# A change to a kernel

A Trainium2 kernel in raw Bass. Each change is traced through the code before it is run; then its result is given, and at the end why.

## The inputs

From the reference program:

~~~python
D_MODEL = 2048
BATCH = 1
SEQ = 128
DEPTH = 1
DEC_BATCH = 1
DEC_SEQ = 512
PAST_LEN = 128
GRID_W = 64
D_RNN = 1024
RNN_BLOCKS = 8
RNN_BS = D_RNN // RNN_BLOCKS
CONV_W = 4
CONV_LEFT = 2
LRU_C = 8.0
N_HEADS = 8
HD = 64
VD = 2 * HD
QK_W = N_HEADS * 2 * HD
ATT_W = N_HEADS * VD
Q_BLOCK = 128
ROPE_BASE = 10000.0
ROPE_AXIS_DIM = HD // 2
N_EXPERTS = 16
D_EXPERT = 1024
EC_FACTOR = 2
EPS = 1e-6
IN_COLS = 2 * D_RNN + 2 * QK_W + ATT_W + 2 * D_MODEL
SPLITS = (D_RNN, 2 * D_RNN, 2 * D_RNN + QK_W, 2 * D_RNN + 2 * QK_W, 2 * D_RNN + 2 * QK_W + ATT_W)
kernel_name = 'hybrid_diffusion_rglru_diffattn_ec'
~~~

The reference program's inputs, by name, type and shape:

~~~text
x_prompt: float32 [1, 128, 2048]
x_sample: float32 [1, 512, 2048]
cache_k: float32 [1, 1, 128, 8, 128]
cache_v: float32 [1, 1, 128, 8, 128]
state_rnn: float32 [1, 1, 2, 1024]
c: float32 [1, 2048]
c_ctx: float32 [2048]
w_mod: float32 [1, 2048, 12288]
b_mod: float32 [1, 12288]
g_pre1: float32 [1, 2048]
g_post1: float32 [1, 2048]
g_pre2: float32 [1, 2048]
g_post2: float32 [1, 2048]
w_in: float32 [1, 2048, 9216]
conv_w: float32 [1, 4, 1024]
conv_b: float32 [1, 1024]
lru_wr: float32 [1, 2, 8, 128, 128]
lru_br: float32 [1, 2, 1024]
lru_wi: float32 [1, 2, 8, 128, 128]
lru_bi: float32 [1, 2, 1024]
lru_lam: float32 [1, 2, 1024]
lam_q1: float32 [1, 64]
lam_k1: float32 [1, 64]
lam_q2: float32 [1, 64]
lam_k2: float32 [1, 64]
g_sub: float32 [1, 128]
w_a_out: float32 [1, 1024, 2048]
w_b_out: float32 [1, 1024, 2048]
w_o: float32 [1, 2048, 2048]
w_router: float32 [1, 2048, 16]
w_e_gate: float32 [1, 16, 2048, 1024]
w_e_up: float32 [1, 16, 2048, 1024]
w_e_down: float32 [1, 16, 1024, 2048]
~~~

## The kernel

This version passes the check below. Parts that the changes do not touch are left out, as marked.

~~~python
from contextlib import ExitStack
import numpy as np
import concourse.bass as bass
from concourse import mybir
F32 = mybir.dt.float32
F32R = mybir.dt.float32r
U32 = mybir.dt.uint32
ALU = mybir.AluOpType
ACT = mybir.ActivationFunctionType
AX = mybir.AxisListType
P = 128
D = 2048
N_LAT, N_CTX = 512, 128
N_TOK = N_LAT + N_CTX
TT = N_TOK // P
HALF = N_TOK // 2
KT = D // P
D_RNN = 1024
NB = D_RNN // P
NH, HD = 8, 64
PAST = 128
NKEY = PAST + N_LAT
NE = 16
D_EXP = 1024
CAP_LAT, CAP_CTX = 2 * N_LAT // NE, 2 * N_CTX // NE
CAP = CAP_LAT + CAP_CTX
EPS = 1e-6
ATT_SCALE = HD ** -0.5
LAM_INIT = 0.2
GRID_W = 64
V_COL, GATE_COL = 4096, 5120
NRAW = 4
NHL = 2
INC = 32
NEH = 3
NSLOT = 8
UNITS = 24
QUADS = [8, 2, 8, 8, 4, 8, NE * 6]
Q_MOD, Q_V, Q_IN, Q_GATE, Q_AB, Q_O, Q_EXP = (sum(QUADS[:i]) for i in range(7))
CW, CB, BR, BI, LAM_, H0, NEG = 0, 4, 5, 7, 9, 11, 13
NPRM = 15
N_PAR = 13
PER_HEAD = 48
# ... lines 44 to 50 stand in the diff
ORDER = (4, 2, 3, 0, 1)
XS_GROUPS = (slice(0, 6), slice(6, 12), slice(12, 16))
def rope_tables():
    pos = np.arange(N_LAT)
    row, col = (pos // GRID_W).astype(np.float32), (pos % GRID_W).astype(np.float32)
    axis = HD // 2
    inv = (np.float32(10000.0) ** (-np.arange(0, axis, 2, dtype=np.float32) / np.float32(axis))).astype(np.float32)
    ang = np.concatenate([row[:, None] * inv, col[:, None] * inv], axis=-1).astype(np.float32)
    f = np.arange(P) % (HD // 2)
    sign = np.where(np.arange(P) % HD < HD // 2, -1.0, 1.0).astype(np.float32)
    return np.stack([np.cos(ang).T[f], np.sin(ang).T[f] * sign[:, None]], axis=1).astype(np.float32)
class Own:
    def __init__(self, eng, sem):
        self.eng, self.sem, self.n, self.off = eng, sem, 0, 0
    def done(self, ins):
        ins.then_inc(self.sem, 1)
        self.n += 1
    def settle(self):
        self.eng.wait_ge(self.sem, self.n + self.off)
    def enter(self, it, per):
        self.start, self.per, self.off = self.n, per, it * per
    def leave(self, count):
        assert self.n - self.start == self.per, (self.n - self.start, self.per)
        self.n, self.off = self.start + count * self.per, 0
def trunk(nc, a, out_ctx, out_lat, out_k, out_v, out_state):
    ctx = ExitStack()
    with ctx:
        base = -(-nc.sbuf_base // 64) * 64
        top = {"at": base}
        def at(name, shape, dt, offset):
            size = int(np.prod(shape[1:])) * 4
            assert offset % 32 == 0 and offset + size <= nc.sbuf_usable_end, (name, offset, size)
            return nc.alloc_sbuf_tensor_at(name, shape, dt, offset=offset)
        def area(size):
            o = top["at"]
            top["at"] += -(-size // 64) * 64
            return o
        def sem(name):
            return ctx.enter_context(nc.semaphore(name))
        def dram(name, shape):
            return nc.dram_tensor(name, shape, F32).ap()
        UB = D * 4
        raw_at = area(NRAW * UB)
        raw = at("raw", [P, NRAW, D], F32, raw_at)
        split_at = area(NHL * UB)
        w_hi = at("w_hi", [P, NHL, D], F32R, split_at)
        w_lo = at("w_lo", [P, NHL, D], F32R, area(NHL * UB))
        ra, rb = area(KT * N_TOK * 4), area(KT * N_TOK * 4)
        hi = at("hi", [P, KT, N_TOK], F32R, ra)
        lo = at("lo", [P, KT, N_TOK], F32R, rb)
        ident = at("ident", [P, P], F32, area(P * 4))
        mean_mat = at("mean_mat", [P, P], F32, area(P * 4))
        prm_at = area(NB * NPRM * 4)
        prm_all = at("prm_all", [P, NB, NPRM], F32, prm_at)
        misc = at("misc", [P, 32], F32, area(128))
        stats = at("stats", [P, 64], F32, area(256))
        state_col = at("state_col", [P, 2 * NB], F32, area(64))
        eps_col, lam_col, gsub_col, ones_col = (misc[:, i:i + 1] for i in range(4))
        s0 = top["at"]
        s_end = nc.sbuf_usable_end
        PLACED = {}
        def place(at0, items):
            o, made = at0, {}
            for name, shape, dt in items:
                made[name] = at(name, shape, dt, o)
                PLACED[name] = o
                o += -(-int(np.prod(shape[1:])) * 4 // 64) * 64
            assert o <= s_end, (o, s_end)
# ... lines 119 to 249 left out
        pool_own, dve_own, act_own = sem("pool_own"), sem("dve_own"), sem("act_own")
        par_loaded, x_loaded = sem("par_loaded"), [sem("x_loaded0"), sem("x_loaded1")]
        S = {n: sem(n) for n in (
            "const_set", "c_loaded", "rows_turned", "cols_ready", "c_act", "c_ready", "small_dve", "small_act",
            "lam_val", "lam_spread",
            "sqrt_x", "xn_ready", "x_turned", "xt_act", "xt_dve", "b_loaded", "m_row_ready", "m_stored",
# ... lines 256 to 298 left out
        def split_hi(act, quad, j, fine=False, slot=None):
            quad, j = quad + j // NRAW, j % NRAW
            slot = j if slot is None else slot
            u = quad * NRAW + j
            act.wait_ge(raw_loaded[j], (quad + 1) * INC)
            for p in range(2 if fine else 1):
                act.wait_ge(halves_used, 2 * u + (p + 1 if fine else 2))
                s = half_of(p) if fine else slice(0, D)
                act.activation(w_hi[:, j % NHL, s], raw[:, slot, s], ACT.Copy).then_inc(hi_ready, 1 if fine else 2)
        def split_lo(dve, quad, j, fine=False, slot=None):
            quad, j = quad + j // NRAW, j % NRAW
            slot = j if slot is None else slot
            u = quad * NRAW + j
            for p in range(2 if fine else 1):
                dve.wait_ge(hi_ready, 2 * u + (p + 1 if fine else 2))
                s = half_of(p) if fine else slice(0, D)
                dve.tensor_tensor(w_lo[:, j % NHL, s], raw[:, slot, s], w_hi[:, j % NHL, s].bitcast(F32),
                                  ALU.subtract).then_inc(lo_ready, 1 if fine else 2)
# ... lines 317 to 339 left out
        def v_split_hi(act, kq, fine):
            start_loaded(act, V_AT[kq])
            for p in range(2 if fine else 1):
                act.wait_ge(halves_used, 2 * (Q_V * NRAW + kq) + 2)
                s = half_of(p) if fine else slice(0, D)
                act.activation(w_hi[:, kq % NHL, s], raw[:, kq, s], ACT.Copy).then_inc(hi_ready, 1 if fine else 2)
# ... lines 346 to 383 left out
        def _(sp):
# ... lines 385 to 398 left out
            def start_load(i, parts):
                if i >= NRAW:
                    what, n = START[i - NRAW]
                    if what == "mod":
                        sp.wait_ge(S["start_used"], n + 1)
                    else:
                        sp.wait_ge(lo_ready, 2 * NRAW + 2 * (Q_V * NRAW + n + 1))
                for dst, src in parts:
                    sp.dma_start(dst, src).then_inc(raw_loaded[i % NRAW], INC // 2)
            for i, (what, n) in enumerate(START):
                if what == "mod":
# ... lines 410 to 412 left out
            for kq in range(4):
                start_load(len(START) + kq, wide(w_in, kq, kq, V_COL + 512))
# ... lines 415 to 690 left out
                pool.wait_ge(S["h2_ready"], q + 1)
                store_h2(q)
            pool.wait_ge(S["h2_stored0"], 3 * 16)
            pool.wait_ge(S["h2_stored1"], 2 * 16)
            def gather(e):
                pool.wait_ge(S["idx_ready"], e + 1)
                plain()
                pool.indirect_dma_start(E["xs"][0:CAP, :], None, d_h2,
                                        bass.IndirectOffsetOnAxis(T["idx_e"][0:CAP, 0:1], 0)
                                        ).then_inc(S["gathered"], 16)
            def scatter(e):
                wait(pool, "ye_ready", 2 * e + 2)
                plain()
                pool.indirect_dma_start(d_f, bass.IndirectOffsetOnAxis(T["sidx"][0:CAP, 0:1], 0), E["ye"][0:CAP, :],
                                        None, compute_op=ALU.add).then_inc(S["scattered"], 16)
                stored("scattered", (e + 1) * 16, "ye_free")
            gather(0)
            with pool.Fori(0, NE - 1) as e:
                gather(e + 1)
                scatter(e)
            scatter(NE - 1)
            change(pool, 5, False)
        @block.scalar
        def _(act):
            give(act, "in_taken", "gate_taken")
            own = Own(act, act_own)
            r1 = A["rows1"]
            for dst, src in ((r1[0:16, :], a["c"][0]), (r1[16:32, :], a["c_ctx"])):
                act.dma_start(dst, src.rearrange("(r p) -> r p", p=P)).then_inc(S["c_loaded"], 16)
            act.dma_start(ident[:], a["ident"]).then_inc(S["c_loaded"], 16)
            act.wait_ge(S["const_set"], 1)
            act.activation(misc[:, 4:5], eps_col, ACT.Silu)
            act.wait_ge(S["cols_ready"], 1)
            act.activation(A["sc"][:], A["cols1"][:], ACT.Silu).then_inc(S["c_act"], 1)
            act.sem_inc(hi_ready, 2 * Q_V * NRAW)
            def load_x(t):
                src = a["x_sample"][0][t * P:(t + 1) * P, :] if t < TT - 1 else a["x_prompt"][0]
                act.dma_start(x_in[:, t, :], src).then_inc(x_loaded[t % 2], 16)
            def square(t):
                act.wait_ge(x_loaded[t % 2], (t // 2 + 1) * 16)
                own.settle()
                own.done(act.activation(A["junk0"][:], x_in[:, t, :], ACT.Square, accum_out=stats[:, t:t + 1]))
                own.settle()
                act.activation(stats[:, 8 + t:9 + t], stats[:, t:t + 1], ACT.Sqrt, bias=eps_col, scale=1.0 / D
                               ).then_inc(S["sqrt_x"], 1)
            def take_x(t):
                for kq in (0, 2):
                    act.wait_ge(S["x_turned"], 4 * t + kq + 1)
                    act.activation(xT[:, 4 * kq:4 * kq + 4, t * P:(t + 1) * P],
                                   ps[:, 4 + kq, :].rearrange("p (k n) -> p k n", k=4), ACT.Copy
                                   ).then_inc(S["xt_act"], 1)
            def tokens(k):
                for v, s in ((0, slice(0, N_LAT)), (1, slice(N_LAT, N_TOK))):
                    own.done(act.activation(xT[:, k, s], xT[:, k, s], ACT.Identity, scale=A["A1"][:, v, k:k + 1],
                                            bias=A["cols3"][:, 32 * v + k:32 * v + k + 1]))
                own.settle()
                act.activation(hi[:, k, :], xT[:, k, :], ACT.Copy).then_inc(S["tok_hi"], 1)
            def row_out(s):
                act.wait_ge(S["start_used"], 4 * s + 4)
                if s >= 2:
                    act.wait_ge(S["rows3_turned"], s - 1)
                act.activation(A["m_rows"][:, s % 2, :], ps[:, start_bank(s), :], ACT.Copy).then_inc(S["row_act"], 1)
            load_x(0)
            load_x(1)
            for t in range(TT):
                square(t)
                if t + 2 < TT:
# ... lines 758 to 772 stand in the diff
            split_hi(act, Q_V, 4)
            act.wait_ge(S["small_dve"], 1)
            act.activation(A["lams"][0:1, 2:4], A["lams"][0:1, 0:2], ACT.Exp).then_inc(S["small_act"], 1)
            act.wait_ge(S["small_dve"], 2)
            act.activation(A["sp_b"][:], A["sp_a"][:], ACT.Exp, scale=-1.0).then_inc(S["small_act"], 1)
            for kq in range(4):
                split_hi(act, Q_V + 1, kq + 1)
            def gates_hi(n):
                wait(act, "xc_ready", n + 1)
                act.activation(xc_hi[:], C["xc"][:], ACT.Copy).then_inc(S["row_act"], 1)
                act.wait_ge(S["lruw_loaded"], n * 32 + 32)
                act.activation(lw_hi[:], C["lru_w"][:], ACT.Copy).then_inc(S["row_act"], 1)
            for u in range(32):
                split_hi(act, Q_IN + u // 4, u % 4 + 1)
                if u == 31:
                    gates_hi(0)
                act.wait_ge(S["in_a_done"], u + 1)
                wait(act, "stage_free", u - 1)
                act.activation(stage[:, u % 2, 0:HALF], ps[:, 5, 0:HALF], ACT.Copy).then_inc(S["in_taken"], 1)
                act.wait_ge(halves_used, used(u + Q_IN * 4 + 1))
                act.activation(stage[:, u % 2, HALF:N_TOK], ps[:, 6, 0:HALF], ACT.Copy).then_inc(S["in_taken"], 1)
                if u % 8 == 6:
                    wait(act, "mod_used", (u // 8 + 1) * KT)
                    act.activation(acc_hi[:], mod_acc[:], ACT.Copy).then_inc(S["mod_hi"], 1)
            act.sem_inc(phase, 1)
            att = C["att"]
            def branch(k):
                brings = {0: (S["z_loaded0"], 16), 3: (S["z_loaded1"], 32), 6: (S["z_loaded1"], 48), NB: (S["z_loaded0"], 32)}
                if k == 0:
                    act.wait_ge(halves_used, used(Q_AB * 4))
                if k in brings:
                    act.wait_ge(*brings[k])
                if k == KT - 1:
                    wait(act, "o_ready", 2 * NH)
                act.activation(hi[:, k, :], z_tile(k), ACT.Copy).then_inc(S["split_in_hi"], 1)
            def ab_second_hi(p):
                act.wait_ge(raw_loaded[1], (Q_AB + 1) * INC)
                act.wait_ge(halves_used, used(Q_AB * 4))
                act.activation(w_hi[:, 1, half_of(p)], raw[:, 1, half_of(p)], ACT.Copy).then_inc(hi_ready, 1)
            def head(h, final):
                def take(j, half):
                    if half == 0:
                        act.wait_ge(S["gate_a_done"], h * 4 + j + 1)
                        wait(act, "g_stage_free", h * 4 + j - 1)
                    else:
                        act.wait_ge(halves_used, used(h * 4 + Q_GATE * 4 + j + 1))
                    act.activation(C["g_stage"][:, j % 2, half * HALF:(half + 1) * HALF], ps[:, 5 + half, 0:HALF],
                                   ACT.Copy).then_inc(S["gate_taken"], 1)
                def lru_gates(d):
                    act.wait_ge(S["lru_mm"], h * 2 + d + 1)
                    for i, dst in ((0, "lr"), (1, "li")):
                        act.activation(halves(L[f"{dst}{d}"][:]), ps[:, 2 * i:2 * i + 2, 0:HALF], ACT.Sigmoid,
                                       bias=C["prm"][:, (BR, BI)[i] + d:(BR, BI)[i] + d + 1]).then_inc(S["lru_sig"], 1)
                def lru_decay(d):
                    act.wait_ge(S["lru_sig"], h * 4 + 2 * d + 2)
                    act.activation(L[f"la{d}"][:], L[f"lr{d}"][:], ACT.Exp, scale=C["prm"][:, NEG + d:NEG + d + 1]
                                   ).then_inc(S["lru_at"], 1)
                    act.wait_ge(S["lru_at"], h * 4 + 2 * d + 1)
                    act.activation(L[f"lr{d}"][:], L[f"lr{d}"][:], ACT.Tanh, scale=C["prm"][:, LAM_ + d:LAM_ + d + 1]
                                   ).then_inc(S["lru_at"], 1)
                def lru_root(d):
                    act.wait_ge(S["lru_q"], h * 2 + d + 1)
                    act.activation(L[f"lr{d}"][:], L[f"ld{d}"][:], ACT.Sqrt).then_inc(S["lru_sqrt"], 1)
                def exps(qt):
                    act.wait_ge(S["score_max"], h * TT + qt + 1)
                    if qt == 0:
                        act.wait_ge(S["y_ready"], h + 1)
                    if qt >= 2:
# ... lines 841 to 931 left out
            def mixed_hi(x, kq, cols):
                for k in range(4 * kq, 4 * kq + 4):
                    if x is hiA and (k == 0 or k >= KT - 2):
# ... lines 935 to 1068 left out
                own.settle()
                act.activation(stats[:, 8 + t:9 + t], stats[:, t:t + 1], ACT.Sqrt, bias=eps_col, scale=1.0 / D
                               ).then_inc(S["f_sqrt"], 1)
            for t in range(TT):
                for p in range(2 if t == TT - 1 else 1):
                    wait(act, "y_done", t + p + 1)
                    s = half_of(p) if t == TT - 1 else slice(0, D)
                    dst = out_lat[0, t * P:(t + 1) * P, s] if t < TT - 1 else out_ctx[0][:, s]
                    act.dma_start(dst, Z["f"][:, t, s]).then_inc(S["y_out"], 16)
            wait(act, "state_row", 1)
            act.dma_start(out_state[0, 0].rearrange("d (b p) -> (d b) p", p=P), state_rows[:]
                          ).then_inc(S["state_stored"], 16)
            act.wait_ge(S["y_out"], (TT + 1) * 16)
            wait(act, "state_stored", 16)
        @block.vector
        def _(dve):
            give(dve, "m_row_ready", "pdT_taken", "bank_taken", "o_ready", "mix_done", "ye_ready")
            dve.sem_inc(lo_ready, 2 * NRAW + 2 * Q_V * NRAW)
            own = Own(dve, dve_own)
            TS, TTn, STT = dve.tensor_scalar, dve.tensor_tensor, dve.scalar_tensor_tensor
            dve.memset(eps_col, EPS)
            dve.memset(mean_mat[:], 1.0 / P)
            dve.memset(A["ones_row"][:], 1.0).then_inc(S["const_set"], 1)
            own.done(dve.memset(A["ones2"][:], 0.0))
            own.settle()
            own.done(dve.memset(A["ones2"][:, 0:4:3], 1.0))
            own.settle()
            dve.tensor_copy(sel[:], A["ones2"][:].rearrange("p (v m) -> p v m", v=2)).then_inc(S["const_set"], 1)
            dve.wait_ge(S["rows_turned"], 1)
            dve.tensor_copy(A["cols1"][:], ps[:, 7, 0:32]).then_inc(S["cols_ready"], 1)
            own.done(dve.memset(c2[:], 0.0))
            dve.tensor_reduce(sel2[:], ident[:].rearrange("p (q r) -> p r q", q=4)[:, 0:2, :], AX.X, ALU.add)
            own.settle()
            dve.wait_ge(S["c_act"], 1)
            dve.tensor_copy(c2[:, :, 0:2], A["sc"][:].rearrange("p (v k) -> p k v", v=2)).then_inc(S["c_ready"], 1)
            def norm_diagonal(t):
                dve.wait_ge(S["sqrt_x"], t + 1)
                own.done(dve.reciprocal(stats[:, 16 + t:17 + t], stats[:, 8 + t:9 + t]))
                own.settle()
                TS(A["diag"][:, t % 2, :], ident[:], stats[:, 16 + t:17 + t], None, ALU.mult).then_inc(S["xn_ready"], 1)
            def take_x(t):
                for kq in (1, 3):
                    dve.wait_ge(S["x_turned"], 4 * t + kq + 1)
                    dve.tensor_copy(xT[:, 4 * kq:4 * kq + 4, t * P:(t + 1) * P],
                                    ps[:, 4 + kq, :].rearrange("p (k n) -> p k n", k=4)).then_inc(S["xt_dve"], 1)
            def mod_columns(s):
                h, g = s // 2, s % 2
                bank, at0 = turn_at(s)
                dve.wait_ge(S["rows3_turned"], s + 1)
                r = ps[:, bank, at0:at0 + 8].rearrange("p (n v) -> p v n", v=2)
                n = 16 * g + 4 * h
                dst = A["cols3"][:].rearrange("p (v n) -> p v n", v=2)[:, :, n:n + 4]
                last = TTn(dst, r, A["cols_b"][:, None, 16 + n:20 + n].to_broadcast([P, 2, 4]), ALU.add)
                if g:
                    own.done(last)
                    own.settle()
                    last = STT(A["A1"][:, :, 4 * h:4 * h + 4], dst, 1.0,
                               A["cols_b"][:, None, 4 * h:4 * h + 4].to_broadcast([P, 2, 4]), ALU.add, ALU.mult)
                last.then_inc(S["a1_ready" if g else "cols_taken"], 1)
            def tokens(k):
                dve.wait_ge(S["tok_hi"], k + 1)
                TTn(lo[:, k, :], xT[:, k, :], hi[:, k, :].bitcast(F32), ALU.subtract).then_inc(S["tok_lo"], 1)
            dve.wait_ge(S["rows_turned"], 2)
            own.done(dve.tensor_copy(A["cols_b"][:], ps[:, 4, 0:48]))
            own.done(dve.tensor_copy(A["cols2"][:], ps[:, 5, 0:105]))
            own.settle()
            for t in range(TT):
# ... lines 1136 to 1143 stand in the diff
                wait(dve, "v_free", c)
                for t in range(TT):
                    if t < TT - 1:
                        dve.wait_ge(S["bank_done"], c * (TT - 1) + t + 1)
                    else:
# ... lines 1149 to 1161 stand in the diff
            dve.wait_ge(par_loaded, N_PAR * 16)
            own.done(TTn(A["lamp"][:], A["lamv"][:, 0:2, :], A["lamv"][:, 2:4, :], ALU.mult))
            own.settle()
            dve.tensor_reduce(A["lams"][0:1, 0:2], A["lamp"][:], AX.X, ALU.add).then_inc(S["small_dve"], 1)
            dve.wait_ge(S["small_act"], 1)
            own.done(TTn(A["lams"][0:1, 4:5], A["lams"][0:1, 2:3], A["lams"][0:1, 3:4], ALU.subtract))
            own.settle()
            TS(A["lams"][0:1, 5:6], A["lams"][0:1, 4:5], LAM_INIT, None, ALU.add).then_inc(S["lam_val"], 1)
            lam16, sa, sb_, sc_, sd = A["cols2"][:, 72:88], A["sp_a"][:], A["sp_b"][:], A["sp_c"][:], A["sp_d"][:]
            own.done(TS(sc_, lam16, -1.0, None, ALU.mult))
            own.settle()
            TTn(sa, lam16, sc_, ALU.max).then_inc(S["small_dve"], 1)
            dve.wait_ge(S["small_act"], 2)
            own.done(TS(sd, sb_, 2.0, None, ALU.add))
            own.settle()
            own.done(dve.reciprocal(sa, sd))
            own.settle()
            own.done(TTn(sb_, sb_, sa, ALU.mult))
            own.settle()
            own.done(TTn(sa, sb_, sb_, ALU.mult))
            own.settle()
            own.done(TS(sd, sa, 1.0 / 15, None, ALU.mult))
            own.settle()
            for n in (13, 11, 9, 7, 5, 3):
                own.done(STT(sd, sd, 1.0 / n, sa, ALU.add, ALU.mult))
                own.settle()
            own.done(STT(sd, sd, 1.0, sb_, ALU.add, ALU.mult))
            own.done(TS(sc_, sc_, 0.0, None, ALU.max))
            own.settle()
            own.done(STT(sd, sd, 2.0, sc_, ALU.mult, ALU.add))
            own.done(dve.tensor_copy(prm_all[:, :, 0:13].rearrange("p b m -> p m b"),
                                     A["cols2"][:, 0:104].rearrange("p (m b) -> p m b", b=NB)))
            own.settle()
            sdv = sd.rearrange("p (m b) -> p m b", b=NB)
            own.done(TS(prm_all[:, :, LAM_:LAM_ + 2].rearrange("p b m -> p m b"), sdv, 8.0, None, ALU.mult))
            own.done(TS(prm_all[:, :, NEG:NEG + 2].rearrange("p b m -> p m b"), sdv, -8.0, None, ALU.mult))
            own.done(TS(gsub_col, A["cols2"][:, 104:105], 1.0 - LAM_INIT, None, ALU.mult))
            take_values(0)
            for kq in range(4):
                split_lo(dve, Q_V + 1, kq + 1)
            dve.wait_ge(S["lam_spread"], 1)
            own.done(dve.tensor_copy(lam_col, ps[:, 7, 0:1]))
            take_values(1)
            def mod_tile(g, k):
                slot = k % NMOD
                per_group = (KT - slot + NMOD - 1) // NMOD
                dve.wait_ge(mod_loaded[slot], 16 * (g * per_group + k // NMOD + 1))
                if k:
                    own.settle()
                for v in range(2):
                    w, c = mod_raw[:, slot, :], A["sc"][:, v * KT + k:v * KT + k + 1]
                    if k == 0:
                        last = TS(mod_acc[:, v, :], w, c, None, ALU.mult)
                    else:
                        last = STT(mod_acc[:, v, :], w, c, mod_acc[:, v, :], ALU.mult, ALU.add)
                    if v == 0:
                        own.done(last)
                own.settle()
                last.then_inc(S["mod_used"], 1)
                wait(dve, "mod_used", g * KT + k + 1)
            def mod_low(g):
                dve.wait_ge(S["mod_hi"], g + 1)
                if g == 0:
                    dve.wait_ge(S["v_stored"], 4 * 16)
                else:
                    dve.wait_ge(S["m_stored"], g * 16)
                for v in range(2):
# ... lines 1229 to 1264 left out
            for u in range(32):
                g, n = u // 8, u % 8
                split_lo(dve, Q_IN + u // 4, u % 4 + 1)
# ... lines 1268 to 1293 left out
            def head(h, final):
                split_lo(dve, Q_GATE + h, 1)
# ... lines 1296 to 1341 left out
                split_lo(dve, Q_GATE + h, 2, slot=gate_slot(2))
# ... lines 1343 to 1386 left out
                for qt in range(1, TT):
                    row_max(qt)
                    if qt == 1:
                        split_lo(dve, Q_GATE + h, 3, slot=gate_slot(3))
# ... lines 1391 to 1397 left out
                split_lo(dve, Q_GATE + h, 4)
# ... lines 1399 to 1423 left out
            split_lo(dve, Q_AB, 2)
# ... lines 1425 to 1444 left out
            for j in range(4):
                if j > 1:
                    split_lo(dve, Q_AB, j + 1)
                mixed(j, j, ab_banks(j, 0), ab_banks(j, 1))
            with dve.Fori(0, 2) as i:
                own.enter(i, 8)
                for j in range(4):
                    split_lo(dve, Q_AB + 1 + i, j + 1)
                    mixed(i * 4 + 4 + j, j, ab_banks(4 + j, 0), ab_banks(4 + j, 1))
            own.leave(2)
            for j in range(4):
                split_lo(dve, Q_AB + 3, j + 1)
# ... lines 1457 to 1483 left out
            def first_norm(ps_):
# ... lines 1485 to 1488 left out
                if ps_ == 0:
                    split_lo(dve, Q_O + 4, 1)
# ... lines 1491 to 1587 left out
            for c in range(4):
                for kq in range(4):
# ... lines 1590 to 1592 left out
                    split_lo(dve, Q_O + c, kq + 1)
# ... lines 1594 to 1605 left out
            split_lo(dve, Q_O + 4, 2)
            second_scale(0)
            split_lo(dve, Q_O + 4, 3)
            second_shift(0)
            residual(1)
            split_lo(dve, Q_O + 4, 4)
            evict(1, 0)
            split_lo(dve, Q_O + 5, 1)
            logits(0)
            split_lo(dve, Q_O + 5, 2)
# ... lines 1616 to 1618 left out
            split_lo(dve, Q_O + 5, 3)
# ... lines 1620 to 1622 left out
            split_lo(dve, Q_O + 5, 4)
            affinities(1)
            evict(1, 1)
            split_lo(dve, Q_O + 6, 1)
            take_affinities(1)
            split_lo(dve, Q_O + 6, 2)
            second_scale(2)
            second_shift(2)
            split_lo(dve, Q_O + 6, 3)
            logits(2)
            split_lo(dve, Q_O + 6, 4)
            affinities(2)
            evict(1, 2)
            for kq in range(4):
                if kq < 3:
                    split_lo(dve, Q_O + 7, kq + 1)
# ... lines 1639 to 1713 left out
            def gain(t):
                dve.wait_ge(*f_loaded(t))
                if t >= 3:
                    wait(dve, "y_done", t - 2)
                own.done(TTn(gained[:, t % 3, :], Z["f"][:, t, :], G2[:, int(t == TT - 1), :], ALU.mult))
            def result(t):
                wait(dve, "f_sqrt", t + 1)
                own.done(dve.reciprocal(stats[:, 16 + t:17 + t], stats[:, 8 + t:9 + t]))
                own.settle()
                for p in range(2 if t == TT - 1 else 1):
                    s = half_of(p) if t == TT - 1 else slice(0, D)
                    STT(Z["f"][:, t, s], gained[:, t % 3, s], stats[:, 16 + t:17 + t], t_out[:, t, s], ALU.mult, ALU.add
                        ).then_inc(S["y_done"], 1)
            gain(0)
            for t in range(TT):
                if t + 1 < TT:
                    gain(t + 1)
                result(t)
            wait(dve, "state_turned", 1)
            dve.tensor_copy(state_rows[:], ps[0:16, 0, 0:P]).then_inc(S["state_row"], 1)
        @block.tensor
        def _(pe):
            pe.sem_inc(halves_used, 2 * NHL + 2 * Q_V * NRAW)
            def turn(out, in_, n=P):
                return pe.transpose(out, in_, ident[0:n, 0:n])
            pe.wait_ge(S["c_loaded"], 48)
            turn(ps[:, 7, 0:32], A["rows1"][:], 32).then_inc(S["rows_turned"], 1)
            def turn_x(t):
                pe.wait_ge(S["xn_ready"], t + 1)
                for kq in range(4):
                    if t:
                        pe.wait_ge(S[("xt_act", "xt_dve")[kq % 2]], 2 * (t - 1) + kq // 2 + 1)
                    for k in range(4 * kq, 4 * kq + 4):
                        last = pe.matmul(ps[:, 4 + kq, (k % 4) * P:(k % 4 + 1) * P], x_in[:, t, k * P:(k + 1) * P],
                                         A["diag"][:, t % 2, :], start=True, stop=True)
                    last.then_inc(S["x_turned"], 1)
            def mod_unit(m):
                i, bank, kp = MOD_AT[m], start_bank(m // 4), m % 4
                start_loaded(pe, i)
                if kp == 0 and m >= 16:
                    pe.wait_ge(S["row_act"], m // 4 - 1)
                for kk in range(4):
                    last = pe.matmul(ps[32 * kk:32 * kk + 32, bank, :], c2[:, 4 * kp + kk, :],
                                     raw[:, i % NRAW, kk * 512:kk * 512 + 512], start=(kp == 0), stop=(kp == 3))
                last.then_inc(S["start_used"], 1)
            def turn_rows(s):
                bank, at0 = turn_at(s)
                pe.wait_ge(S["row_act"], s + 1)
                if s % 2:
                    pe.wait_ge(S["cols_taken"], s // 2 + 1)
                elif s > 2:
                    pe.wait_ge(S["a1_ready"], s // 2)
                for n in range(4):
                    last = pe.matmul(ps[:, bank, at0 + 2 * n:at0 + 2 * n + 2], A["m_rows"][:, s % 2, n * P:(n + 1) * P],
                                     sel2[:], start=True, stop=True)
                last.then_inc(S["rows3_turned"], 1)
            def turn_parameters():
                pe.wait_ge(par_loaded, N_PAR * 16)
                turn(ps[:, 4, 0:48], A["rows3"][:], 48)
                turn(ps[:, 5, 0:105], A["rows2"][:], 105).then_inc(S["rows_turned"], 1)
            def spread_lambda():
                pe.wait_ge(S["lam_val"], 1)
                pe.matmul(ps[:, 7, 0:1], A["ones_row"][:], A["lams"][0:1, 5:6], start=True, stop=True
                          ).then_inc(S["lam_spread"], 1)
            pe.wait_ge(S["c_ready"], 1)
            mod_unit(0)
            mod_unit(1)
# ... lines 1781 to 1789 stand in the diff
            pe.wait_ge(S["xt_dve"], 2 * TT)
            def wide(quad, c, first_bank_free, out_sem, tok_wait):
                for kq in range(4):
                    unit_wait(pe, quad, kq)
                    for kk in range(4):
                        k = 4 * kq + kk
                        tok_wait(k)
                        s = slice(kk * 512, (kk + 1) * 512)
                        for t in range(TT):
                            if k == 0:
                                first_bank_free(t)
                            ts = slice(t * P, (t + 1) * P)
                            last = three(pe, ps[:, t, :], hi[:, k, ts], lo[:, k, ts], w_hi[:, kq % 2, s],
                                         w_lo[:, kq % 2, s], k == 0, k == KT - 1)
# ... lines 1804 to 1810 stand in the diff
                pe.wait_ge(S["tok_lo"], k + 1)
                for t in range(TT):
                    ts = slice(t * P, (t + 1) * P)
                    last = three(pe, ps[:, t, :], hi[:, k, ts], lo[:, k, ts], w_hi[:, kq % 2, s], w_lo[:, kq % 2, s],
# ... lines 1815 to 1833 stand in the diff
                ms = slice(half * HALF, (half + 1) * HALF)
                for k in ks:
                    s = slice(k * P, (k + 1) * P)
                    wh, wl = w_hi[:, j % 2, s], w_lo[:, j % 2, s]
                    out = ps[:, bank, 0:HALF]
                    pe.matmul(out, wl, hi[:, k, ms], start=(k % 16 == 0), stop=False)
                    pe.matmul(out, wh, lo[:, k, ms], start=False, stop=False)
                    last = pe.matmul(out, wh, hi[:, k, ms], start=False, stop=(k == KT - 1))
                return last
            def sum_mod(g):
                pe.wait_ge(S["mod_lo"], (g + 1) * 2)
                wait(pe, "m_row_ready", g + 2)
                wait(pe, "bank_taken", 2 * TT)
                for b in range(4):
                    s = slice(b * 512, (b + 1) * 512)
                    for v in range(2):
                        pe.matmul(ps[0:2, b, :], sel[:, v, :], acc_hi[:, v, s], start=(v == 0), stop=False)
                        last = pe.matmul(ps[0:2, b, :], sel[:, v, :], acc_lo[v][:, s], start=False, stop=(v == 1))
                last.then_inc(S["mod_summed"], 1)
            pe.wait_ge(S["const_set"], 2)
            with pe.Fori(0, 4) as g:
                for n in range(8):
                    unit_wait(pe, Q_IN + g * 2 + n // 4, n % 4)
                    for half in range(2):
                        wait(pe, "in_taken", (g * 8 + n) * 2 + half - 1)
                        last = unit_piece(n % 4, half, range(KT), 5 + half)
                        last.then_inc(*((S["in_a_done"], 1) if half == 0 else (halves_used, 2)))
                sum_mod(g)
            pe.sem_inc(phase, 1)
            wait(pe, "bank_taken", 2 * TT)
            wait(pe, "in_taken", 2 * 32)
            def mean_square(h):
                pe.wait_ge(S["o_sq"], h + 1)
                pe.matmul(ps[:, 2, :], mean_mat[:], o_sq[:, 0:N_LAT], start=True, stop=True)
                pe.matmul(ps[:, 3, 0:P], mean_mat[:], o_sq[:, N_LAT:], start=True, stop=True).then_inc(S["ms_done"], 1)
            def head(h, steps):
                def keys():
                    pe.wait_ge(S["kp_loaded"], h * 16 + 16)
                    pe.wait_ge(S["k_loaded"], h * 80 + 16)
                    wait(pe, "pdT_taken", h * TT)
                    turn(ps[:, 4, 0:P], C["k_past"][:])
                    turn(ps[:, 7, 0:P], C["k"][:, N_LAT:]).then_inc(S["kt_done"], 1)
                def lru(d):
                    if d == 0:
                        wait(pe, "m_row_ready", 6)
                        wait(pe, "gates_lo", 2 * h + 2)
                        wait(pe, "o_ready", h * 2)
                    else:
                        pe.wait_ge(S["lru_sig"], h * 4 + 2)
                    for i in range(2):
                        for half in range(2):
                            ms = slice(half * HALF, (half + 1) * HALF)
                            last = three(pe, ps[:, 2 * i + half, 0:HALF], lw_hi[:, 2 * d + i, :], lw_lo[:, 2 * d + i, :],
                                         xc_hi[:, ms], xc_lo[:, ms], True, True)
                    last.then_inc(S["lru_mm"], 1)
                def scores(qt):
                    if qt == 0:
                        pe.wait_ge(S["lru_sig"], h * 4 + 4)
                        pe.wait_ge(S["qk_ready"], h * 4 + 4)
                        pe.wait_ge(S["kt_taken"], h * 2 + 2)
                    else:
                        pe.wait_ge(S["score_exp"], h * 2 * TT + 2 * qt)
                    for c in range(2):
                        rows = slice(c * HD, (c + 1) * HD)
                        q = C["q"][rows, qt * P:(qt + 1) * P]
                        if qt < TT - 1:
                            for half in range(2):
                                last = pe.matmul(ps[:, 2 * c + half, 0:HALF], q,
# ... lines 1902 to 1990 left out
            def o_unit(ps_, c, kq, amid=None):
# ... lines 1992 to 1994 left out
                for kk in range(4):
# ... lines 1996 to 2014 left out
                    if amid is not None:
                        amid(kk)
# ... lines 2017 to 2076 left out
            def amid_second(c, kq):
                turns_at, routes_at = (2, 3) if c == 0 else (1, 2)
                def amid(kk):
# ... lines 2080 to 2085 left out
                return amid
# ... lines 2087 to 2103 left out
            def expert_half(e, k, p, out, b, s_hi, s_lo, start, stop, first_bank=None):
                pe.wait_ge(lo_ready, 2 * NRAW + 2 * exp_unit(e, k) + p + 1)
                for n in range(2):
                    s = slice(p * 1024 + n * 512, p * 1024 + (n + 1) * 512)
                    last = three(pe, out[:, b + n, :], s_hi, s_lo, we_hi[:, k % NEH, s], we_lo[:, k % NEH, s], start, stop)
                    if first_bank is not None and n == 0:
# ... lines 2110 to 2172 left out
~~~

## The check

Each version is built for the chip and then run in the instruction-level simulator with its race detector on. The run must end, and the outputs must be finite and agree with the reference within bounds. A version can fail by a data race, a semaphore race, a deadlock, NaN or inf, wrong values, a read of memory that it has not written, or a refusal by the build. The simulator fills memory that was never written with NaN and refuses most reads of bytes that still belong to an earlier tile. The race detector takes semaphore waits and drains, with what follows from them, as order. Queue order serves between TensorE's matmuls and transposes, except in the row-tile case below; on another engine it does not order a compute instruction's write after an earlier compute instruction's read, whatever the distance. It also counts as data races, when nothing orders them, two engines on one PSUM bank and 32-partition quadrant, reads included; two matmuls from different row tiles of one tiling mode into one bank and quadrant; and two Pool instructions in which different Q7 cores both read or both write the same 16 partitions, the cores being counted from each operand's start partition. A wait on an engine's compute instruction covers its earlier compute instructions. Most reads of SBUF or PSUM bytes last written under another tensor's name are refused, padding included.

## Change 1, to the kernel above

~~~diff
--- before.py
+++ after.py
@@ -44,7 +44,8 @@
 NMOD = 3
 MOD_TILES = (3, 3, 3, 3, 2, 2, 0, 0)
 MOD_FROM = [sum(MOD_TILES[:n]) for n in range(8)]
-START = [x for h in range(4) for x in [("mod", m) for m in range(8 * h, 8 * h + 8)] + [("v", h)]]
+START = [("mod", m) for m in range(8)] + [("v", 0)] + [x for h in range(1, 4) for x in [
+    ("mod", 8 * h + m) for m in range(4)] + [("v", h)] + [("mod", 8 * h + m) for m in range(4, 8)]]
 MOD_AT = {m: i for i, (what, m) in enumerate(START) if what == "mod"}
 V_AT = {m: i for i, (what, m) in enumerate(START) if what == "v"}
 assert all(i % NRAW == m for m, i in V_AT.items()) and len(START) == (Q_V + 1) * NRAW
@@ -758,15 +759,16 @@
                     load_x(t + 2)
                 if t:
                     take_x(t - 1)
-            take_x(TT - 1)
             row_out(0)
             row_out(1)
+            take_x(TT - 1)
             act.sem_inc(phase, 1)
             for h in range(4):
                 if h:
                     row_out(2 * h)
+                v_split_hi(act, h, True)
+                if h:
                     row_out(2 * h + 1)
-                v_split_hi(act, h, True)
                 act.wait_ge(S["a1_ready"], h + 1)
                 for k in range(4 * h, 4 * h + 4):
                     tokens(k)
@@ -1136,8 +1138,8 @@
                 norm_diagonal(t)
                 if t:
                     take_x(t - 1)
+            mod_columns(0)
             take_x(TT - 1)
-            mod_columns(0)
             mod_columns(1)
             dve.sem_inc(phase, 1)
             def take_values(c):
@@ -1149,13 +1151,13 @@
                         dve.wait_ge(halves_used, used((Q_V + c + 1) * 4))
                     dve.tensor_copy(v_stage[:, t, :], ps[:, t, :]).then_inc(S["bank_taken"], 1)
             for h in range(4):
+                split_lo(dve, Q_V, h, fine=True)
                 if h:
                     mod_columns(2 * h)
                     mod_columns(2 * h + 1)
                 if h == 3:
                     dve.sem_inc(S["mod_used"], CREDIT["mod_used"])
                     dve.sem_inc(S["m_row_ready"], 2)
-                split_lo(dve, Q_V, h, fine=True)
                 for k in range(4 * h, 4 * h + 4):
                     tokens(k)
             split_lo(dve, Q_V, 4)
@@ -1781,9 +1783,10 @@
             turn_parameters()
             for m in range(2, 8):
                 mod_unit(m)
+                if m == 7:
+                    turn_rows(0)
                 if m >= 3:
                     turn_x(m - 3)
-            turn_rows(0)
             turn_rows(1)
             pe.sem_inc(phase, 1)
             pe.wait_ge(S["xt_act"], 2 * TT)
@@ -1804,7 +1807,7 @@
                             if k == KT - 1 and t < TT - 1:
                                 last.then_inc(out_sem, 1)
                     last.then_inc(halves_used, 2)
-            def first_values(k, m):
+            def first_values(k, amid=None):
                 kq, s = k // 4, slice(k % 4 * 512, k % 4 * 512 + 512)
                 if k % 4 == 0:
                     unit_wait(pe, Q_V, kq)
@@ -1815,19 +1818,42 @@
                                  k == 0, k == KT - 1)
                     if k == KT - 1 and t < TT - 1:
                         last.then_inc(S["bank_done"], 1)
+                    if amid is not None and t == 1:
+                        turn_rows(amid)
                 if k % 4 == 3:
                     last.then_inc(halves_used, 2)
-                if m is not None:
+            def mod_units(a, b):
+                for m in range(a, b):
                     mod_unit(m)
-                    mod_unit(m + 1)
-            for h in range(1, 4):
-                for k in range(4 * h - 4, 4 * h):
-                    first_values(k, 8 * h + 2 * (k % 4))
-                    if k % 4 == 2:
-                        turn_rows(2 * h)
-                turn_rows(2 * h + 1)
+            mod_units(8, 9)
+            first_values(0)
+            mod_units(9, 11)
+            first_values(1)
+            mod_units(11, 13)
+            first_values(2)
+            turn_rows(2)
+            mod_units(13, 16)
+            first_values(3, amid=3)
+            mod_units(16, 18)
+            first_values(4)
+            mod_units(18, 20)
+            first_values(5)
+            mod_units(20, 21)
+            first_values(6)
+            turn_rows(4)
+            mod_units(21, 24)
+            first_values(7, amid=5)
+            mod_units(24, 26)
+            first_values(8)
+            mod_units(26, 28)
+            first_values(9)
+            mod_units(28, 30)
+            first_values(10)
+            turn_rows(6)
+            mod_units(30, 32)
+            first_values(11, amid=7)
             for k in range(12, KT):
-                first_values(k, None)
+                first_values(k)
             spread_lambda()
             wide(Q_V + 1, 1, lambda t: wait(pe, "bank_taken", t + 1), S["bank_done"], lambda k: None)
             def unit_piece(j, half, ks, bank):
~~~

### Trace

1. Hunks in order.
   - `START`: reorders the 36 `raw` loads; touches `MOD_AT`, `V_AT`, `raw_loaded`, `start_used`, `lo_ready`.
   - ACT start: `row_out(0)`, `row_out(1)` go before `take_x(TT-1)`; touches `row_act`, `A["m_rows"]`, banks 4 and 6, `xt_act`.
   - ACT loop: `v_split_hi(h)` moves between `row_out(2h)` and `row_out(2h+1)`; touches `w_hi`, `hi_ready`.
   - DVE start: `mod_columns(0)` goes before `take_x(TT-1)`; touches `cols3`, `cols_taken`, `xt_dve`.
   - DVE loop: `split_lo(Q_V, h)` goes before the two `mod_columns`.
   - PE start: `turn_rows(0)` goes after `mod_unit(7)` and before `turn_x(4)`.
   - PE `first_values`: the argument becomes `amid`, which calls `turn_rows` after t=1.
   - PE sequence: unrolled by hand with a new interleaving.

2. START positions.
   - mod 0–7 at 0–7, v0 at 8, mod 8–11 at 9–12, v1 at 13, mod 12–19 at 14–21, v2 at 22, mod 20–27 at 23–30, v3 at 31, mod 28–31 at 32–35.
   - The assert asks for `i % NRAW == m`: 8%4=0, 13%4=1, 22%4=2, 31%4=3. The length is 36 = (Q_V+1)*4 with Q_V=8, so the assert holds.
   - Each slot receives nine loads, so load 36 makes `raw_loaded[0]` reach 10*INC, which `split_hi(act, Q_V, 4)` needs (quad 9).

3. Is any `raw` slot refilled too early? `start_load(i)` waits on `START[i-4]`, in the same slot.
   - A mod tenant waits `start_used >= n+1`. PE runs units in ascending order, so that count names the unit.
   - A v tenant waits `lo_ready` 74, 76, 78 or 80. The start is 8+64=72, and each fine split adds 2.
   - `split_lo` waits `hi_ready`, so ACT's read of that slot is over as well. Loads 36–39 wait on mod 28–31, which are `START[32..35]`. This closes.

4. Start phase: can it deadlock?
   - PE runs `turn_x(0..3)` at m=3..6, then mod 7, then `turn_rows(0)`, which waits `row_act >= 1`.
   - ACT's loop ends with `take_x(3)`, fed by `turn_x(3)`. `row_out(0)` then needs `start_used >= 4` and `row_out(1)` needs 8; both are met before `turn_rows(0)`.
   - DVE finishes `norm_diagonal(4)` and `take_x(3)`, then waits `rows3_turned >= 1` in `mod_columns(0)`. That comes from `turn_rows(0)`.
   - `turn_x(4)` needs `xn_ready >= 5` and the takes of t=3, all earlier. `turn_rows(1)` needs `row_act` 2 and `cols_taken` 1, both supplied. There is no cycle.

5. Could the early turn collide in PSUM? `turn_at` and `start_bank` are left out.
   - In the old order, PE's `turn_rows(0)` was not held behind DVE's last take, so its bank cannot be 5 or 7 without a race there. It was held behind ACT's last take, so banks 4 and 6 are not excluded by that argument alone.
   - The mod accumulators of s=0,1 live across `turn_x`, which fills banks 4–7, so those accumulators lie in 0–3. The turn bank for s=0,1 is plausibly there too, but no printed line proves it. In that case DVE's read during `turn_x(4)` meets no writer.
   - `first_values(0)` is the next writer of banks 0–4, after `tok_lo >= 1`, which DVE posts after `mod_columns(1)`. No fault is shown.

6. Could `m_rows` written before `turn_x(4)` overlay `x_in` or `diag`? The placements are left out. No printed line shows an overlap.

7. `mod_units(8, 9)` now precedes `first_values(0)`. Does it overwrite a live bank?
   - Both `xt_act >= 2*TT` and `xt_dve >= 2*TT` are waited just before, so the readers of 4–7 are done.
   - `turn_rows(1)` already waited `row_act >= 2`, so `row_out(0)` and `row_out(1)` have read their banks too.
   - The s=2..7 banks must avoid 0–4, where `first_values` accumulates. The only uncertain party is `mod_columns(1)` reading the s=1 turn bank, which is the unseen map of step 5.

8. Main loop, h=1.
   - PE: mod 8, fv0, 9–10, fv1, 11–12, fv2, `turn_rows(2)`. Load 12 (mod 11) waits for v0's split, which DVE does first. `turn_rows(2)` needs `row_act >= 3`: `row_out(2)` needs `start_used` 12 and `rows3_turned` 1, both met.
   - mod 13–15: load 17 (mod 15) waits `lo_ready` 76, v1's split. ACT does `v_split_hi(1)` right after `row_out(2)`, with `halves_used` 68 already there; load 13 needs mod 8 only. DVE's `split_lo(1)` now stands before `mod_columns(2)`, so it does not depend on later turns.
   - `row_out(3)` needs `start_used` 16, supplied by mod 15. fv3 then calls `turn_rows(3)`: `row_act` 4, and `cols_taken` 2 from `mod_columns(2)`, which needed only `turn_rows(2)`. This closes.

9. Middle, h=2.
   - mod 16 needs `row_act` 3. fv4 needs v1's halves and `tok_lo` 5, after `mod_columns(3)`, which follows `turn_rows(3)`. mod 20 needs `row_act` 4.
   - `turn_rows(4)` needs `row_act` 5 (`start_used` 20 suffices) and `a1_ready` 2.
   - mod 23's load 26 waits for v2's split. `v_split_hi(2)` needs `halves_used` 70 = 68+2, posted by fv3; its load 22 needs mod 16.
   - `row_out(5)` needs 24 units; mod 23 precedes fv7. `turn_rows(5)` gets `row_act` 6 and `cols_taken` 3.

10. Last, h=3.
    - mod 24 needs `row_act` 5 and mod 28 needs 6. Loads 32 and 33 need mods 25 and 26.
    - `turn_rows(6)` needs `row_act` 7 (28 units; 29 are done) and `a1_ready` 3.
    - Load 35 (mod 31) waits v3's split: `halves_used` 72 from fv7, and load 31 behind mod 24. `row_out(7)` needs 32 units, all before fv11. `turn_rows(7)` needs `cols_taken` 4 from `mod_columns(6)`.
    - fv12–15 need `tok_lo` 13–16, after `mod_columns(7)`. The unit lists cover 8..31 once each.

11. Buffer reuse and accumulation.
    - `m_rows[s%2]` is rewritten only after `rows3_turned >= s-1`, so the turn of s-2 has read it.
    - An accumulator bank is reused at m=16, 20, 24, 28 behind `row_act` 3, 4, 5, 6, the evictions of s=2..5.
    - An amid turn starts a matmul between t=1 and t=2 of a running sum. The Trainium skill's PSUM page says a `first_mm` write clears bits only over its own bank and quadrants, so a turn outside banks 0–4 leaves the sums alone. Once fv0 has begun, the turn bank for s≥2 must already avoid 0–4 in the earlier version, where `turn_rows(2)` also ran between `first_values` calls.
    - `last.then_inc(halves_used, 2)` still names `first_values`' own local `last`, t=4.

12. Turns against DVE reads: odd turns wait `cols_taken`, even ones above 2 wait `a1_ready`. `turn_rows(2)` follows fv0, whose `tok_lo >= 1` comes after `mod_columns(1)`. The `phase` increments after the start still follow every moved start call on each engine, and the h=3 credits still follow `mod_columns(7)`.

13. No cycle, miscount or unordered access was found. The riskiest new access is `turn_rows(0)` ahead of `turn_x(4)`: the wait side closes by `pe.wait_ge(S["row_act"], s + 1)`, while the bank map and `m_rows` placement remain unseen. A pass is the forecast.

Verdict before the run: it passes the check (chance of passing: 85 in 100).

### Result

The version failed with a data race.

~~~text
RaceCondition: Single-core race (core 0)
READ(xT_62) without proper synchronization with prior op WRITE(xT_62) which is Activation instruction #31, but this READ is only synchronized with Activation instructions through #30.
Prior Instruction I-1913 : ACT Activation wait:S[x_turned]>=17 out=[dt.float32@xT_62_set+512:[[10240, 128], [640, 4], [1, 128]]] in=[dt.float32@ps_set+2048:[[4096, 128], [1, 512]], 0, 1, 0] func=ActivationFunctionType.Copy  update:S[xt_act]++1
Current Instruction I-1924 : ACT Activation out=[dt.float32@xT_62_set+512:[[10240, 128], [1, 128]]] in=[dt.float32@xT_62_set+512:[[10240, 128], [1, 128]], dt.float32@cols3_73_set+32:[[64, 128], [1, 1]], dt.float32@A1_82_set+16:[[32, 128], [1, 1]], 0] func=ActivationFunctionType.Identity  update:S[act_own]++1
  Fi
~~~

## Trying a fix

The prior op is ACT's `take_x(4)`, kq=0: it waits `x_turned` 17 and writes columns 512 to 639 of k tiles 0 to 3. The current op is the `ACT.Identity` of `tokens(0)` on tile 0, also on ACT, covered only through Activation #30. In the old order `row_out(1)` followed `take_x(TT - 1)`, so its `row_act` 2, through `turn_rows(1)`, `rows3_turned` 2, `mod_columns(1)` and `a1_ready` 1, covered the takes. Moving `take_x(TT - 1)` below `row_out(1)` put them behind that increment. `v_split_hi` for h=0 adds nothing: `halves_used` 66 is met by the initial 68. A repair must order ACT's `tokens` reads, by a wait or an explicit drain, after its own last takes. One wait on `xt_act` 10, directly after them, covers both kq and keeps the new order. DVE's takes still precede `mod_columns(1)`.

~~~diff
--- before.py
+++ after.py
@@ -763,4 +763,5 @@
             row_out(1)
             take_x(TT - 1)
+            act.wait_ge(S["xt_act"], 2 * TT)
             act.sem_inc(phase, 1)
             for h in range(4):
~~~

Ten increments of `xt_act` come from five calls with two takes each, all issued before the wait, so 2 * TT is reached and no later take is needed. PE already waits for the same count. `turn_x(4)` needs nothing that ACT issues after this wait, so no cycle arises. Both halves of the takes are then ordered before every `tokens` call. The remaining risk is a second fault in the unseen bank map or placements, such as `mod_unit(8)` against `mod_columns(1)`. Chance of passing: 86 in 100.

The patched version passed the check.

The run confirms that the missing order was ACT's own and that one wait supplies it; it was not run on a chip. The patch cures the fault and keeps every hunk, though none was tested alone. The `phase` increment and h=0's `v_split_hi` now also wait for the last takes. The reported reader is in `tokens(0)`, so the wait might stand beside the one on `a1_ready`; that placement was not run, and it also rests on what the left-out lines take `phase` to cover.

## Why change 1 failed

By the check's rule, a wait on an engine's compute instruction covers its earlier compute instructions, not its later ones, and outside TensorE queue order does not stand in for a wait.

On a chip the harm is unclear: the Trainium skill's VectorE page measured stale same-engine reads between neighbouring instructions, a ScalarE accumulator case included, but one intervening DVE op removed it. Here another take, two splits and an Identity intervene; not run.

The trace in hindsight. No step visited the `xT` read in `tokens(0)`. Step 1 named `xt_act` for the second hunk, yet step 4 followed that hunk's `row_out` calls only for deadlock, and step 7 checked `xt_act >= 2*TT` only on PE. Step 13's "No cycle, miscount or unordered access was found" therefore left out ACT's write against its own read. Listing which ACT instructions still precede `row_out(1)` would have shown the t=4 take outside the chain.

Step 13's choice of riskiest access, `turn_rows(0)`, was also off: the fault lay in the reordered ACT pair. A smaller slip is in step 10: "28 units; 29 are done" should be 30, since `mod_units(28, 30)` has issued units 0 to 29 by `turn_rows(6)`.

To carry over. When an instruction is moved past the one whose semaphore a later wait reaches through other engines, recheck every access that relied on that chain for its order against the moved instruction, on the same engine as well as on others, because the chain covers only what precedes the signalling instruction.
